# A change to a kernel

A Trainium2 kernel in Tile. Each change is traced through the code before it is run; then its result is given, and at the end why.

## The inputs

From the reference program:

~~~python
D_MODEL = 1024
BATCH = 1
SEQ = 1024
DEPTH = 1
CTX_LEN = 256
GRID_W = 64
CHUNK = 128
ROWS_PER_CHUNK = CHUNK // GRID_W
MIX_W = D_MODEL
S5_W = D_MODEL // 4
GM_W = MIX_W - S5_W
GM_HEAD_DIM = 128
GM_HEADS = GM_W // GM_HEAD_DIM
S5_GROUP = 16
S5_GROUPS = S5_W // S5_GROUP
S5_STATE = 64
IN_COLS = S5_W + 2 * GM_W
N_EXPERTS = 16
CAPACITY_FACTOR = 2
D_FF = 2816
ALPHA = (2.0 * DEPTH) ** 0.25
BETA = (8.0 * DEPTH) ** -0.25
LN_EPS = 1e-6
kernel_name = 'hybrid_gmlp_s5_ecmoe_prefix_dit_block'
_first_inputs = setup_inputs
_narrow_inputs = setup_inputs
~~~

The reference program's inputs, by name, type and shape:

~~~text
x: float32 [1, 1024, 1024]
c: float32 [1, 1024]
ctx: float32 [1, 256, 1024]
c_ctx: float32 [1024]
w_ada: float32 [1, 1024, 6144]
b_ada: float32 [1, 6144]
w_in: float32 [1, 1024, 1792]
gm_ws: float32 [1, 6, 128, 128]
gm_bs: float32 [1, 6, 128]
s5_a_re: float32 [1, 2, 16, 64]
s5_a_im: float32 [1, 2, 16, 64]
s5_log_step: float32 [1, 2, 16]
s5_b_re: float32 [1, 2, 16, 64, 16]
s5_b_im: float32 [1, 2, 16, 64, 16]
s5_c_re: float32 [1, 2, 16, 16, 64]
s5_c_im: float32 [1, 2, 16, 16, 64]
s5_d: float32 [1, 16, 16]
s5_w_glu: float32 [1, 256, 256]
s5_b_glu: float32 [1, 256]
w_out: float32 [1, 1024, 1024]
ln1_g: float32 [1, 1024]
ln1_b: float32 [1, 1024]
w_router: float32 [1, 1024, 16]
moe_w_gate: float32 [1, 16, 1024, 2816]
moe_w_up: float32 [1, 16, 1024, 2816]
moe_w_down: float32 [1, 16, 2816, 1024]
ln2_g: float32 [1, 1024]
ln2_b: float32 [1, 1024]
~~~

## The kernel

This version passes the check below. Parts that the changes do not touch are left out, as marked.

~~~python
import math
from contextlib import ExitStack
import concourse.bass as bass
import concourse.tile as tile
from concourse import mybir
from concourse._compat import with_exitstack
F32 = mybir.dt.float32
F32R = mybir.dt.float32r
BF = mybir.dt.bfloat16
I32 = mybir.dt.int32
AF = mybir.ActivationFunctionType
OP = mybir.AluOpType
PSUM = bass.MemoryType.PSUM
D = 1024
SEQ = 1024
NT = SEQ // 128
E = 16
DFF = 2816
ALPHA = 2.0 ** 0.25
LN_EPS = 1e-6
MAGIC = 12582912.0
PI = math.pi
PPE = 33
PULL0 = 12
PULL1 = 2
PULL2 = 4
AHEAD = 4
SMALL = [("ident", 128), ("combo", 130), ("before", 128), ("cc", 16), ("b_ada", 48), ("gm_bs", 6), ("b_glu", 2),
         ("w_router", 128), ("dcol", 8), ("id2", 16), ("tidx", 8), ("pidx", 1), ("slots", 128)]
def bc(ap, shape):
    return ap.to_broadcast(shape)
class S5:
    def __init__(self, nc, pool, psum, psum_tr, ident, id2, dcol):
        self.nc, self.ps, self.ptr = nc, psum, psum_tr
        self.ident, self.id2, self.dcol = ident, id2, dcol
        self.half = [pool, pool]
    def more(self, pool):
        self.half[1] = pool
    def t(self, name, *shape, tag=None, q=0):
        return self.half[q % 2].tile([128, *shape], F32, name=name, tag=tag or name)
# ... lines 41 to 54 left out
    def cmul(self, o, a, b, t):
        v = self.nc.vector
        v.tensor_tensor(t[0], a[0], b[0], OP.mult)
        v.tensor_tensor(t[1], a[1], b[1], OP.mult)
        v.tensor_tensor(t[2], a[0], b[1], OP.mult)
        v.tensor_tensor(t[3], a[1], b[0], OP.mult)
        v.tensor_tensor(o[0], t[0], t[1], OP.subtract)
        v.tensor_tensor(o[1], t[2], t[3], OP.add)
    def powers(self, out, base, n, t, sq):
# ... lines 64 to 68 left out
        k, i, cur = 2, 0, base
        while k < n:
            nxt = (sq[0][:, :, i:i + 1], sq[1][:, :, i:i + 1])
            self.cmul(nxt, cur, cur, [x[:, :, 0:1] for x in t])
            m = min(k, n - k)
            self.cmul([o[:, :, k:k + m] for o in out], [o[:, :, 0:m] for o in out],
                      [bc(x, [128, 16, m]) for x in nxt], [x[:, :, 0:m] for x in t])
            cur, k, i = nxt, k + m, i + 1
            yield
        return cur
    def flip(self, out, src, n, order):
        for c in range(2):
            o = out[c].rearrange("p (q d r) k -> p q d r k", q=4, d=2)
            s = src[c].rearrange("p (q d r) k -> p q d r k", q=4, d=2)
            for d in range(2):
                x = s[:, :, d, :, 0:n]
                self.nc.vector.tensor_copy(o[:, :, d], x if order[d] > 0 else x[:, :, :, ::-1])
    def load(self, src):
        self.par = self.t("par", 4, 160, tag="z0").rearrange("p a b -> p (a b)")
        self.nc.sync.dma_start(self.par[:, 0:560], src[:, 0:560])
    def load_c(self, src):
        self.pc = self.t("pc", 512)
        self.nc.sync.dma_start(self.pc, src[:, 560:1072])
    def params(self):
# ... lines 93 to 141 left out
        v.tensor_tensor(y, lm, ai, OP.mult)
        v.tensor_tensor(x, x, y, OP.subtract)
        v.tensor_tensor(fi, x, inv, OP.mult)
        yield
        self.bb = (self.t("bbr", 16, 16), self.t("bbi", 16, 16))
        self.bz = (self.t("bzr", 16, 32), self.t("bzi", 16, 32))
        self.cmul(self.bb, (bc(fr[:, :, None], [128, 16, 16]), bc(fi[:, :, None], [128, 16, 16])), (br, bi), t4)
        for i in range(2):
            v.memset(self.bz[i], 0.0)
            for gp in range(2):
                rows = slice(64 * gp, 64 * gp + 64)
                v.tensor_scalar(self.bz[i][rows, :, 16 * gp:16 * gp + 16], self.bb[i][rows], -1.0 if i else 1.0, None,
                                op0=OP.mult)
        yield
# ... lines 156 to 158 left out
        v.tensor_tensor(self.r8, x, x, OP.mult)
        yield from self.powers(pw, [x[:, :, None] for x in lam], 9, t4, sq)
        self.pa = [self.t(f"pa{i}", 16, 9) for i in range(2)]
        self.pb = [self.t(f"pb{i}", 16, 8) for i in range(2)]
# ... lines 163 to 178 left out
        yield
        w8 = yield from self.powers(pw, ph, 16, t4, sq)
        self.eb = [self.t(f"eb{i}", 16, 16) for i in range(2)]
        self.flip(self.eb, pw, 16, (1, -1))
# ... lines 183 to 186 left out
        for c in range(2):
            v.tensor_copy(b16[c], w16[c])
        yield from self.powers(pw, b16, 10, t4, sq)
        self.ea = [self.t(f"ea{i}", 16, 10) for i in range(2)]
        self.flip(self.ea, pw, 10, (1, -1))
    def tmps(self, *shape):
        n = 1
        for s in shape:
            n *= s
        r = []
        for i in range(2):
            x = self.t(f"tmp{i}", 640, tag=f"tmp{i}")[:, 0:n]
            if len(shape) == 3:
                x = x.rearrange("p (a b c) -> p a b c", a=shape[0], b=shape[1])
            elif len(shape) == 2:
                x = x.rearrange("p (a b) -> p a b", a=shape[0])
            r.append(x)
        return r
    def cmul2(self, o, a, b, t, conj=False):
        v = self.nc.vector
        v.tensor_tensor(t[0], a[0], b[0], OP.mult)
        v.tensor_tensor(t[1], a[1], b[1], OP.mult)
        yield
        v.tensor_tensor(o[0], t[0], t[1], OP.add if conj else OP.subtract)
        v.tensor_tensor(t[0], a[0], b[1], OP.mult)
        yield
        v.tensor_tensor(t[1], a[1], b[0], OP.mult)
        v.tensor_tensor(o[1], t[0], t[1], OP.subtract if conj else OP.add)
        yield
    def lift_b(self, q):
        c = slice(4 * q, 4 * q + 4)
        sh = [128, 4, 8, 16]
        self.bl = [self.t(f"bl{i}", 4, 8, 16, tag=f"bp{i}", q=q) for i in range(2)]
        yield from self.cmul2(self.bl, [bc(x[:, c, :, None], sh) for x in self.pb],
                              [bc(x[:, c, None, :], sh) for x in self.bb], self.tmps(4, 8, 16))
    def turn_b(self):
        self.blT = [self.t(f"blT{i}", 4, 128) for i in range(2)]
        for i in range(2):
            ps = self.ptr()
            for k in range(4):
                self.nc.tensor.transpose(ps[:, k * 128:(k + 1) * 128], self.bl[i][:, k].rearrange("p j h -> p (j h)"),
                                         self.ident)
            self.nc.scalar.activation(self.blT[i].rearrange("p c x -> p (c x)"), ps, AF.Copy)
    def lift_c(self, q):
        c = slice(4 * q, 4 * q + 4)
        sh = [128, 4, 9, 16]
        cri = [self.pc[:, 256 * i:256 * i + 256].rearrange("p (c h) -> p c h", h=16) for i in range(2)]
        self.cx = [self.t(f"cx{i}", 4, 9, 16, q=q) for i in range(2)]
        yield from self.cmul2(self.cx, [bc(x[:, c, :, None], sh) for x in self.pa],
                              [bc(x[:, c, None, :], sh) for x in cri], self.tmps(4, 9, 16))
    def phasors(self, q):
        c = slice(4 * q, 4 * q + 4)
        sh = [128, 4, 10, 16]
        e = [self.t(f"e{i}", 4, 160) for i in range(2)]
        yield from self.cmul2([x.rearrange("p c (a b) -> p c a b", a=10) for x in e],
                   [bc(x[:, c, :, None], sh) for x in self.ea], [bc(x[:, c, None, :], sh) for x in self.eb],
                   self.tmps(4, 10, 16))
        self.e = e
    def toeplitz(self, q, dma, tz):
        nc, v = self.nc, self.nc.vector
        t0 = self.t("t0", 2, 16, 16)[0:32]
        ps = self.ptr()
        for d in range(2):
            for r in range(2):
                cc = d * 2 + r
                for i in range(2):
                    nc.tensor.matmul(ps[0:32, cc * 128:(cc + 1) * 128], self.bz[i][:, 4 * q + cc, :],
                                     self.cx[i][:, cc, d:d + 8, :].rearrange("p b h -> p (b h)"),
                                     start=(i == 0), stop=(i == 1))
        x = ps.rearrange("p (d r b h) -> p d r b h", d=2, r=2, b=8)[0:32]
        nc.scalar.activation(t0[:, :, 7:15, :], x[:, 0], AF.Copy)
        nc.scalar.activation(t0[:, :, 0:7, :], x[:, 1, :, 0:7], AF.Copy)
        nc.scalar.activation(t0[:, :, 15, :], x[:, 1, :, 7], AF.Copy)
        yield "pause"
        v.tensor_tensor(t0[:, :, 7], t0[:, :, 7], t0[:, :, 15], OP.add)
        for r in range(2):
            v.scalar_tensor_tensor(t0[:, r, 7, :], self.id2[0:32], self.dcol[0:32, 2 * q + r:2 * q + r + 1],
                                   t0[:, r, 7, :], op0=OP.mult, op1=OP.add)
        yield "pause"
        dma(tz[q], t0.rearrange("p r b h -> p (r b h)"))
        yield "pause"
        yield "pause"
        self.T = self.t("T", 2, 2, 128, q=q)
        for gp in range(2):
            o = tz[q, 16 * gp:16 * gp + 16]
            dma(self.T[:, :, gp], bass.AP(tensor=o.tensor, offset=o.offset, ap=[[16, 8], [512, 16], [256, 2], [1, 128]]))
    def drive(self, q, u, mm):
        nc, v = self.nc, self.nc.vector
        self.z = [self.t(f"z{i}", 4, 160) for i in range(2)]
        ps = []
        for d in range(2):
            for i in range(2):
                p = (self.ptr if d else mm)()
                ps.append(p[:, 0:320].rearrange("p (r n) -> p r n", r=2))
                for r in range(2):
                    for gp in range(2):
                        rows = slice(gp * 64, gp * 64 + 64)
                        g = 4 * q + 2 * r + gp
                        w = self.blT[i][:, d * 2 + r, rows]
                        if d == 0:
                            nc.tensor.matmul(p[rows, r * 160:r * 160 + 160], w, u[:, g, :], start=True, stop=True)
                        else:
                            nc.tensor.matmul(p[rows, r * 160:r * 160 + 128], w, u[:, g, 32:160], start=True,
                                             stop=True)
                            nc.tensor.matmul(p[rows, r * 160 + 128:r * 160 + 160], w, u[:, g, 0:32], start=True,
                                             stop=True)
            yield "pause"
        for d in range(2):
            c = slice(2 * d, 2 * d + 2)
            yield from self.cmul2([x[:, c] for x in self.z], [x[:, c] for x in self.e], ps[2 * d:2 * d + 2],
                                  self.tmps(2, 160), conj=True)
    def scan(self, q):
        v = self.nc.vector
        for i in range(2):
            for c in range(4):
                z = self.z[i][:, c]
                if c >= 2:
                    z = z[:, ::-1]
                if c % 2 == 0:
                    yield
                v.tensor_tensor_scan(z, bc(self.r8[:, 4 * q + c:4 * q + c + 1], [128, 160]), z, 0.0, OP.mult, OP.add)
        self.P = [self.t(f"P{i}", 4, 128, tag=f"bp{i}", q=q) for i in range(2)]
        for d in range(2):
            c = slice(2 * d, 2 * d + 2)
            n = slice(31, 159) if d == 0 else slice(1, 129)
            er, ei = (x[:, c, n] for x in self.e)
            zr, zi = (x[:, c, n] for x in self.z)
            t = self.tmps(2, 128)
            yield
            v.tensor_tensor(t[0], er, zr, OP.mult)
            v.tensor_tensor(t[1], ei, zi, OP.mult)
            v.tensor_tensor(self.P[0][:, c], t[0], t[1], OP.subtract)
            yield
            v.tensor_tensor(t[0], er, zi, OP.mult)
            v.tensor_tensor(t[1], ei, zr, OP.mult)
            v.scalar_tensor_tensor(self.P[1][:, c], t[0], -1.0, t[1], op0=OP.mult, op1=OP.subtract)
    def read(self, q, u, mm, P, T, cx):
        nc = self.nc
        out = [mm(), mm()]
        for r in range(2):
            o = [ps[:, r * 128:(r + 1) * 128] for ps in out]
            for gp in range(2):
                g = 2 * r + gp
                nc.tensor.matmul(o[gp], u[:, 4 * q + g, 32:160], T[:, r, gp, :], start=True, stop=False)
            for d in range(2):
                cc = d * 2 + r
                for i in range(2):
                    for gp in range(2):
                        rows = slice(gp * 64, gp * 64 + 64)
                        nc.tensor.matmul(o[gp], P[i][rows, cc, :],
                                         cx[i][rows, cc, 1 - d:9 - d, :].rearrange("p b h -> p (b h)"),
                                         start=False, stop=(d == 1 and i == 1))
        return [ps[:, 0:256].rearrange("p (r i h) -> p r i h", r=2, i=8) for ps in out]
@with_exitstack
def block_kernel(ctx: ExitStack, tc: tile.TileContext, a: dict, out: bass.AP):
    nc = tc.nc
    v, act, pe, pool = nc.vector, nc.scalar, nc.tensor, nc.gpsimd
    dram = ctx.enter_context(tc.tile_pool(name="dram", bufs=1, space=bass.MemoryType.DRAM))
    K = ctx.enter_context(tc.tile_pool(name="consts", bufs=1))
    S_ = ctx.enter_context(tc.tile_pool(name="slots", bufs=1))
    ctx.enter_context(tc.manual_schedule())
    pp = tc.tile_pool(name="psum", bufs=1, space=PSUM)
    banks = {"pool": pp.__enter__(), "mm": 4, "tr": 2, "ac": 2}
    def bank(name):
        return banks["pool"].tile([128, 512], F32, name=name, bufs=banks[name])
    def mm():
        return bank("mm")
    def trp():
        return bank("tr")
    def acp():
        return bank("ac")
    x_d = a["x"].rearrange("(t p) d -> t p d", p=128)
    mix_d = dram.tile([NT, 128, 768], F32, name="mix_d")
    n2_d = dram.tile([SEQ, D], F32, name="n2_d")
    tz_d = dram.tile([4, 32, 512], F32, name="tz_d")
    g_d = dram.tile([2, D], F32, name="g_d")
    acc_d = dram.tile([SEQ, D], F32, name="acc_d")
# ... lines 364 to 366 left out
    for h in range(1, 6):
        for _ in range(2 if h < 4 else 1):
            ada_at[pair] = len(src)
            src += [a["w_ada"][8 + 2 * pair], a["w_ada"][9 + 2 * pair]]
            pair += 1
        if h < 5:
            w_at[h + 1] = len(src)
            src.append(a["w_in"][h + 2])
    wo_at = len(src)
    src += [a["w_out"][i] for i in (1, 2, 3, 0)]
    n_pre = len(src)
    seq = []
    for e in range(E):
        for n in range(6):
            g = 2 if n < 5 else 1
            b = e * PPE + n * 6
            seq += [(e, n, "g", j, b + j) for j in range(g)]
# ... lines 384 to 388 left out
    raw = {}
    state = {"next": 0}
    def load_next():
        i = state["next"]
        if i >= len(src):
            return
        if i < 8:
            t = S_.tile([128, 2048], F32, name="rawa", tag="big", bufs=8)
        else:
            tag = "raw" if i < n_pre else ("raw", "wh", "wl")[(i - n_pre) % 3]
            t = S_.tile([128, 2048], F32, name="raw", tag=tag, bufs=2)
        nc.sync.dma_start(t, src[i])
        raw[i] = t
        state["next"] = i + 1
    sp = K.tile([128, a["small"].shape[1]], F32, name="sp")
    nc.sync.dma_start(sp, a["small"])
    off = {}
    o = 0
    for name, w in SMALL:
        off[name] = sp[:, o:o + w]
        o += w
    ident, combo, before = off["ident"], off["combo"], off["before"]
    bcol = off["b_ada"].rearrange("p (c o) -> p c o", o=1)
    w_r = off["w_router"].rearrange("p (k e) -> p k e", e=E)
    mhalf = K.tile([128, 8], F32, name="mhalf")
    v.memset(mhalf, -0.5)
    def stats(x, st, mv, rstd, w=512):
        for i in range(x.shape[1] // w):
            v.bn_stats(st[:, i], x[:, i * w:(i + 1) * w])
        v.bn_aggr(mv, st)
        pool.tensor_scalar(rstd, mv[:, 1:2], LN_EPS, None, op0=OP.add)
        pool.tensor_tensor(rstd, rstd, mhalf[:, 0:1], OP.pow)
    def open_pool(name, side=None):
        c = tc.tile_pool(name=name, bufs=1, side=side) if side else tc.tile_pool(name=name, bufs=1)
        return c, c.__enter__()
    def close(c):
        c.__exit__(None, None, None)
    def row_stats(x):
        st = K.tile([128, 2, 6], F32, name="st", bufs=3)
        mv = K.tile([128, 2], F32, name="mv", bufs=3)
        rstd = K.tile([128, 1], F32, name="rstd", bufs=3)
        stats(x, st, mv, rstd)
        return mv, rstd
    pa, A_ = open_pool("s5", "right")
    px, X_ = open_pool("tokens", "right")
    pw, W_ = open_pool("workA")
    s5 = S5(nc, A_, acp, trp, ident, off["id2"], off["dcol"])
    s5.load(a["s5par"])
    items = [("c", t) for t in range(2)] + [("x", t) for t in range(NT)]
    NI = len(items)
    tok, turned, xm = {}, {}, {}
    def tok_load(i):
        if i >= NI:
            return
        kind, t = items[i]
        xt = X_.tile([128, D], F32, name="xt", bufs=3)
        nc.sync.dma_start(xt, x_d[t] if kind == "x" else a["ctx"][t * 128:(t + 1) * 128])
        tok[i] = [xt, None]
    def tok_stats(i):
        if i < NI:
            tok[i][1] = row_stats(tok[i][0])
    def tok_norm(i):
        if i < NI:
            xt, (mv, rstd) = tok[i]
            v.tensor_scalar(xt, xt, mv[:, 0:1], rstd, op0=OP.subtract, op1=OP.mult)
    def tok_turn(i):
        if i >= NI:
            return
        xt = tok.pop(i)[0]
        turned[i] = []
        for half in range(2):
            p = trp()
            for c in range(4):
                k = 4 * half + c
                pe.transpose(p[:, c * 128:(c + 1) * 128], xt[:, k * 128:(k + 1) * 128], ident)
            turned[i].append(p)
    def take(i):
        kind, t = items[i]
        s = slice(t % 2 * 128, t % 2 * 128 + 128)
        return [x[:, :, s] for x in xm[kind, t // 2]]
    def tok_mod(i):
# ... lines 470 to 472 left out
        if t % 2 == 0:
            xm[kind, t // 2] = [S_.tile([128, 8, 256], F32R, name=n, tag="big", bufs=8) for n in ("xmH", "xmL")]
        mod = mod1[:, :, 0 if kind == "x" else 1]
        hi, lo = take(i)
        for half, p in enumerate(turned.pop(i)):
            t = X_.tile([128, 4, 128], F32, name="xmt", bufs=2)
            for c in range(4):
                k = 4 * half + c
                act.activation(t[:, c], p[:, c * 128:(c + 1) * 128], AF.Identity, scale=mod[:, 8 + k:9 + k],
                               bias=mod[:, k:k + 1])
            s = slice(4 * half, 4 * half + 4)
            act.activation(hi[:, s], t, AF.Copy)
            v.tensor_tensor(lo[:, s], t, hi[:, s].bitcast(F32), OP.subtract)
    def ada_piece(i, p):
        t = raw[i].rearrange("p (k n) -> p k n", k=8)
        for r in range(2):
            for c in range(4):
                k = 2 * c + r
                pe.matmul(p[32 * c:32 * c + 32], s_t[:, k, :], t[:, k, :], start=(r == 0), stop=(r == 1),
                          tile_position=(0, 32 * c))
    def ada_pair(i, pl, tag, bufs):
        p = mm()
        ada_piece(i, p[:, 0:256])
        ada_piece(i + 1, p[:, 256:512])
        rows = pl.tile([128, 512], F32, name="arow", tag=tag, bufs=bufs)
        act.activation(rows, p, AF.Copy)
        return rows
    def conv_w(i):
        h = S_.tile([128, 8, 256], F32R, name="wh", bufs=2)
        l = S_.tile([128, 8, 256], F32R, name="wl", bufs=2)
        t = raw[i].rearrange("p (k n) -> p k n", k=8)
        act.activation(h, t, AF.Copy)
        v.tensor_tensor(l, t, h.bitcast(F32), OP.subtract)
        return h, l
    def proj(p, xh, xl, w):
        for k in range(8):
            pe.matmul(p, xh[:, k], w[0][:, k], start=(k == 0), stop=False)
            pe.matmul(p, xh[:, k], w[1][:, k], start=False, stop=False)
            pe.matmul(p, xl[:, k], w[0][:, k], start=False, stop=(k == 7))
    zk = A_.tile([128, 8, 256], F32, name="zk")
    def z_s5(i):
        kind, t = items[i]
        if kind == "c":
            t += 6
        p = mm()
        proj(p[:, 0:256], *take(i), ws5)
        z = X_.tile([128, 256], F32, name="zs5", bufs=2)
        act.activation(z, p[:, 0:256], AF.Copy)
        pool.dma_start(zk[t * 16:(t + 1) * 16], z)
    def by_group(q, t, s):
        act.activation(t[s], zk.rearrange("p j (g h) -> p g j h", h=16)[s, 4 * q:4 * q + 4, ::-1], AF.Copy)
        return t.rearrange("p g j h -> p g (j h)")
    ctx_done, lat_done = [], []
    def s5_flow():
        yield from s5.params()
        while not ctx_done:
            yield "pause"
        U = A_.tile([128, 16, 160], F32, name="U")
        c = slice(96, 128)
        for q2 in range(2):
            zts = [by_group(2 * q2 + q, A_.tile([128, 4, 8, 16], F32, name="zt", tag=f"bp{q}"), c) for q in range(2)]
            yield "pause"
            p = trp()
            for g in range(8):
                pe.transpose(p[:, g * 32:(g + 1) * 32], zts[g // 4][c, g % 4], ident[c, c])
            act.activation(U[:, 8 * q2:8 * q2 + 8, 0:32], p[:, 0:256].rearrange("p (g c) -> p g c", g=8), AF.Copy)
        yield from s5.lift_b(0)
        yield from s5.lift_c(0)
        yield "pause"
        s5.turn_b()
        yield from s5.phasors(0)
        yield "pause"
        yield from s5.toeplitz(0, act.dma_start, tz_d)
        while not lat_done:
            yield "pause"
        for g4 in range(4):
            zt = by_group(g4, H_.tile([128, 4, 8, 16], F32, name="zt", bufs=2), slice(0, 128))
            yield "pause"
            p = trp()
            for g in range(4):
                pe.transpose(p[:, g * 128:(g + 1) * 128], zt[:, g], ident)
            act.activation(U[:, 4 * g4:4 * g4 + 4, 32:160], p.rearrange("p (g c) -> p g c", g=4), AF.Copy)
        yk = A_.tile([128, 8, 256], F32, name="yk", tag="zk")
        yield "pause"
        for q in range(4):
            yield from s5.drive(q, U, acp)
            yield from s5.scan(q)
            now = s5.P, s5.T, s5.cx
            if q < 3:
                yield from s5.lift_b(q + 1)
            yield "pause"
            r = s5.read(q, U, acp, *now)
            for gp in range(2):
                o = yk.rearrange("p i (g h) -> p g i h", g=16)[:, 4 * q + gp:4 * q + 4:2]
                act.activation(o, r[gp], AF.Gelu_apprx_tanh)
            yield
            if q < 3:
                yield from s5.lift_c(q + 1)
                s5.turn_b()
                yield from s5.phasors(q + 1)
                yield "pause"
                yield from s5.toeplitz(q + 1, act.dma_start, tz_d)
        yield "pause"
        gT = A_.tile([128, 2, SEQ], F32, name="gT", tag="U")
        for ch in range(2):
            for b in range(2):
                p = trp()
                for c in range(4):
                    pe.transpose(p[:, c * 128:(c + 1) * 128], yk[:, 4 * b + c, ch * 128:(ch + 1) * 128], ident)
                o = gT[:, ch].rearrange("p (k i) -> p i k", i=8)[:, 4 * b:4 * b + 4]
                act.activation(o, p.rearrange("p (i k) -> p i k", i=4), AF.Copy)
            yield "pause"
        while not heads_last:
            yield "pause"
        sH.append(S_.tile([128, 2, SEQ], F32R, name="sH", tag="wh", bufs=2))
        sL.append(S_.tile([128, 2, SEQ], F32R, name="sL", tag="wl", bufs=2))
        for b in range(2):
            for ch in range(2):
                p = acp()
                s = slice(512 * b, 512 * b + 512)
                for k in range(2):
                    pe.matmul(p, wglu[:, k, ch * 128:(ch + 1) * 128], gT[:, k, s], start=(k == 0), stop=(k == 1))
                sg = H_.tile([128, 512], F32, name="sg", tag="zt", bufs=2)
                act.activation(sg, p, AF.Sigmoid, bias=off["b_glu"][:, ch:ch + 1], scale=1.0)
                v.tensor_tensor(sg, sg, gT[:, ch, s], OP.mult)
                act.activation(sH[0][:, ch, s], sg, AF.Copy)
                v.tensor_tensor(sL[0][:, ch, s], sg, sH[0][:, ch, s].bitcast(F32), OP.subtract)
                yield "pause"
    sH, sL, heads_last = [], [], []
    flow = s5_flow()
    def pull(n):
        for _ in range(n):
            if next(flow, None) == "pause":
                break
    for _ in range(8):
        load_next()
    tok_load(0)
    load_next()
    tok_load(1)
    load_next()
    tok_load(2)
    s5.load_c(a["s5par"])
    s_t = K.tile([128, 8, 32], F32, name="s_t")
    v.memset(s_t, 0.0)
    act.activation(s_t[:, :, 0:2], off["cc"].rearrange("p (k c) -> p k c", c=2), AF.Silu)
    mod1 = K.tile([128, 16, 2], F32, name="mod1")
    mod2 = K.tile([128, 16], F32, name="mod2")
    pull(PULL0)
    tok_stats(0)
    pull(1)
    tok_norm(0)
    tok_stats(1)
    pull(1)
    tok_norm(1)
    cols1 = acp()
    ws = W_.tile([128, 6, 128], F32, name="ws")
    for i in range(0, 8, 2):
        rows = ada_pair(i, X_, "xmt", 2)
        for c in range(4):
            k = 2 * i + c
            pe.matmul(cols1[:, 2 * k:2 * k + 2], rows[:, c * 128:(c + 1) * 128], combo[:, 0:2], start=True, stop=True)
    tok_turn(0)
    tok_load(3)
    c1 = cols1[:, 0:32].rearrange("p (c o) -> p c o", o=2)
    v.tensor_tensor(mod1, c1, bc(bcol[:, 0:16], [128, 16, 2]), OP.add)
    v.tensor_scalar(mod1[:, 8:16], mod1[:, 8:16], 1.0, None, op0=OP.add)
    ws5 = conv_w(8)
# ... lines 640 to 642 left out
    live, stored = {}, []
    def head_a(h, t):
        p = mm()
        proj(p[:, 0:256], *take(t + 2), wc)
        uv = W_.tile([128, 256], F32, name="uv", bufs=4)
        act.activation(uv, p[:, 0:256], AF.Gelu_apprx_tanh)
        st = W_.tile([128, 1, 6], F32, name="hst", bufs=4)
        mv = W_.tile([128, 2], F32, name="hmv", bufs=4)
        rstd = W_.tile([128, 1], F32, name="hrstd", bufs=4)
        stats(uv[:, 128:256], st, mv, rstd, 128)
        live[h, t] = uv, mv, rstd
    def head_n(h, t):
        uv, mv, rstd = live[h, t]
        v.tensor_scalar(uv[:, 128:256], uv[:, 128:256], mv[:, 0:1], rstd, op0=OP.subtract, op1=OP.mult)
    def head_b(h, t):
        uv = live.pop((h, t))[0]
        p = mm()
        pe.matmul(p[:, 0:128], ws[:, h, :], uv[:, 128:256], start=True, stop=True)
        m = W_.tile([128, 128], F32, name="mixu", bufs=4)
        v.scalar_tensor_tensor(m, p[:, 0:128], off["gm_bs"][:, h:h + 1], uv[:, 0:128], op0=OP.add, op1=OP.mult)
        stored.append((mix_d[t, :, h * 128:(h + 1) * 128], m))
    units = [(h, t) for h in range(6) for t in range(NT)]
    NU = len(units)
    def unit(i):
        if i < NU:
            head_a(*units[i])
        if 1 <= i <= NU:
            head_n(*units[i - 1])
        if 3 <= i:
            act.dma_start(*stored.pop(0))
        if 2 <= i <= NU + 1:
            head_b(*units[i - 2])
    arows = {}
    def ada_a(n):
        arows[n] = ada_pair(ada_at[n], H_, "arow", 1)
        load_next()
        load_next()
    def ada_b(n):
        rows = arows.pop(n)
        p = mm()
        if n in (0, 1, 6, 7):
            pe.matmul(p[0:1], combo[:, 0:1], rows, start=True, stop=True)
            act.activation(rows[0:1], p[0:1], AF.Copy)
            act.dma_start(g_d[n // 6:n // 6 + 1, 512 * (n % 2):512 * (n % 2) + 512], rows[0:1])
            return
        for c in range(4):
            pe.matmul(p[:, 2 * c:2 * c + 2], rows[:, c * 128:(c + 1) * 128], combo[:, 0:2], start=True, stop=True)
        j = 4 * (n - 2)
        m = mod2[:, j:j + 4]
# ... lines 692 to 695 left out
    def load_row(i, row, b):
        nc.sync.dma_start(row, bc(g_d[i:i + 1], [128, D]))
        nc.sync.dma_start(b, bc(a["b_ada"][0:1, 2048 + 3072 * i:3072 + 3072 * i], [128, D]))
    wo = {}
    def conv_wo(i):
        t = raw[wo_at + i].rearrange("p (k n) -> p k n", k=2)
        h, l = [S_.tile([128, 2, D], F32R, name=n, tag="big", bufs=8) for n in ("woH", "woL")]
        act.activation(h, t, AF.Copy)
        v.tensor_tensor(l, t, h.bitcast(F32), OP.subtract)
        k = 2 * ((i + 1) % 4)
        wo[k] = h[:, 0], l[:, 0]
        wo[k + 1] = h[:, 1], l[:, 1]
    tok_mod(0)
    for i in range(NI + 1):
# ... lines 710 to 723 left out
        if i == 4:
            ctx_done.append(1)
        if i == NI - 1:
            wn = conv_w(10)
            load_next()
        pull(1 if i < 3 else PULL1)
    lat_done.append(1)
    close(px)
    ph, H_ = open_pool("s5more", "right")
    s5.more(H_)
    wglu = H_.tile([128, 2, 256], F32, name="wglu")
    nc.sync.dma_start(wglu, a["w_glu"])
    n_ada = 0
    for i in range(NT, NU):
# ... lines 738 to 740 left out
        unit(i)
        if h < 4 and t in (0, 3) or h >= 4 and t == 0:
            ada_a(n_ada)
            n_ada += 1
        if n_ada - 1 in arows and t in (1, 4):
            ada_b(n_ada - 1)
        if t == 6 and h + 1 < 6:
            wn = conv_w(w_at[h + 1])
            load_next()
        if h == 5:
            heads_last.append(1)
            if t in (2, 4, 6):
                conv_wo(t // 2 - 1)
                load_next()
        pull(PULL2)
    for i in range(3):
        unit(NU + i)
    for _ in flow:
        pass
    conv_wo(3)
    close(ph)
    close(pa)
    close(pw)
    pb, B_ = open_pool("phaseB")
    lg = K.tile([128, NT, E], F32, name="lg")
    loaded = {}
    def b_load(t):
        ml = B_.tile([128, 768], F32, name="ml", bufs=3)
        nc.sync.dma_start(ml, mix_d[t])
        xt = B_.tile([128, D], F32, name="xr", bufs=3)
        nc.sync.dma_start(xt, x_d[t])
        loaded[t] = ml, xt
    mixT = {}
    def b_tr(t):
        ml = loaded[t][0]
        mh = B_.tile([128, 6, 128], F32R, name="mh", bufs=2)
        mL = B_.tile([128, 6, 128], F32R, name="mL", bufs=2)
        for c0, n in ((0, 4), (4, 2)):
            p = trp()
            for c in range(n):
                pe.transpose(p[:, c * 128:(c + 1) * 128], ml[:, (c0 + c) * 128:(c0 + c + 1) * 128], ident)
            x = p[:, 0:n * 128].rearrange("p (c k) -> p c k", c=n)
            act.activation(mh[:, c0:c0 + n], x, AF.Copy)
            v.tensor_tensor(mL[:, c0:c0 + n], x, mh[:, c0:c0 + n].bitcast(F32), OP.subtract)
        mixT[t] = mh, mL
    live_r, live_n, live_h = {}, {}, {}
    def b_mm(t):
        mh, mL = mixT.pop(t)
        s = slice(t * 128, (t + 1) * 128)
        out = []
        for half in range(2):
            n = slice(512 * half, 512 * half + 512)
            p = mm()
            for i, k in enumerate((2, 3, 4, 5, 6, 7, 0, 1)):
                xh, xl = (sH[0][:, k, s], sL[0][:, k, s]) if k < 2 else (mh[:, k - 2], mL[:, k - 2])
                wh, wl = wo[k]
                pe.matmul(p, xh, wh[:, n], start=(i == 0), stop=False)
                pe.matmul(p, xh, wl[:, n], start=False, stop=False)
                pe.matmul(p, xl, wh[:, n], start=False, stop=(i == 7))
            out.append(p)
        return out
    def b_res(t, half, p):
        if half == 0:
            live_r[t] = [B_.tile([128, D], F32, name="r", bufs=2), None]
        r = live_r[t][0]
        n = slice(512 * half, 512 * half + 512)
        v.tensor_tensor(r[:, n], p[half], g1row[:, n], OP.mult)
        if half:
            v.scalar_tensor_tensor(r, loaded.pop(t)[1], ALPHA, r, op0=OP.mult, op1=OP.add)
            live_r[t][1] = row_stats(r)
    def b_ln(t):
        r, (mv, rstd) = live_r[t]
        v.scalar_tensor_tensor(r, r, mv[:, 0:1], l1g, op0=OP.subtract, op1=OP.mult)
        v.scalar_tensor_tensor(r, r, rstd, l1b, op0=OP.mult, op1=OP.add)
        st = B_.tile([128, D], F32, name="accst", bufs=2)
        act.activation(st, r, AF.Copy, scale=ALPHA)
        pool.dma_start(acc_d[t * 128:(t + 1) * 128], st)
        live_r[t][1] = row_stats(r)
    def b_norm(t):
        r, (mv, rstd) = live_r.pop(t)
        n2 = B_.tile([128, D], F32, name="n2", bufs=2)
        v.tensor_scalar(n2, r, mv[:, 0:1], rstd, op0=OP.subtract, op1=OP.mult)
        pool.dma_start(n2_d[t * 128:(t + 1) * 128], n2)
        live_n[t] = n2
    def b_route_a(t):
        n2 = live_n.pop(t)
        hT = B_.tile([128, 8, 128], F32, name="hT", bufs=2)
        for half in range(2):
            p = trp()
            for c in range(4):
                k = 4 * half + c
                pe.transpose(p[:, c * 128:(c + 1) * 128], n2[:, k * 128:(k + 1) * 128], ident)
            for c in range(4):
                k = 4 * half + c
# ... lines 835 to 837 left out
    def b_route_b(t):
        hT = live_h.pop(t)
        p = acp()
        for k in range(8):
            pe.matmul(p[:, 0:E], hT[:, k], w_r[:, k], start=(k == 0), stop=(k == 7))
        act.activation(lg[:, t], p[:, 0:E], AF.Copy)
    b_load(0)
    g1row = B_.tile([128, D], F32, name="g1row")
    brow = B_.tile([128, D], F32, name="brow")
    load_row(0, g1row, brow)
    b_load(1)
    l1g = B_.tile([128, D], F32, name="l1g")
    l1b = B_.tile([128, D], F32, name="l1b")
    nc.sync.dma_start(l1g, bc(a["lnrows"][0:1], [128, D]))
    nc.sync.dma_start(l1b, bc(a["lnrows"][1:2], [128, D]))
    b_load(2)
    for _ in range(3):
# ... lines 855 to 880 left out
    C_ = ctx.enter_context(tc.tile_pool(name="phaseC", bufs=1))
    banks = {"pool": ctx.enter_context(tc.tile_pool(name="psumC", bufs=1, space=PSUM)), "mm": 3, "tr": 2, "ac": 2,
# ... lines 883 to 885 left out
    mx = C_.tile([128, NT, 1], F32, name="mx")
    aff = C_.tile([128, NT, E], F32, name="aff")
    v.tensor_reduce(mx[:, :, 0], lg, axis=mybir.AxisListType.X, op=OP.max)
    v.tensor_tensor(aff, lg, bc(mx, [128, NT, E]), OP.subtract)
    act.activation(aff, aff, AF.Exp)
    v.tensor_reduce(mx[:, :, 0], aff, axis=mybir.AxisListType.X, op=OP.add)
    v.reciprocal(mx, mx)
    v.tensor_tensor(aff, aff, bc(mx, [128, NT, E]), OP.mult)
    aux = C_.tile([128, NT, E, 5], BF, name="aux")
    res = C_.tile([128, NT, E], F32, name="res")
# ... lines 896 to 903 left out
    slots = off["slots"]
    ones1 = C_.tile([128, 1], BF, name="ones1")
    v.memset(ones1, 1.0)
    route = {}
    def route_flow(e):
        row = C_.tile([128, NT, 128], F32, name="affrow", bufs=1)
# ... lines 910 to 917 left out
        for c in range(NT):
            gt = C_.tile([128, NT + 1, 128], BF, name="gt", bufs=2)
# ... lines 920 to 928 left out
        rk = C_.tile([128, NT], F32, name="rk", bufs=1)
        v.tensor_copy(rk, p[:, 0:NT])
        oh = C_.tile([128, NT, 128], BF, name="oh", bufs=1)
# ... lines 932 to 937 left out
        ax = C_.tile([128, 8], F32, name="ax", bufs=2)
        v.tensor_copy(ax[:, 0:5], p[:, 0:5])
        idx = C_.tile([128, 1], I32, name="idx", bufs=2)
# ... lines 941 to 943 left out
        xg = C_.tile([128, D], F32, name="xg", bufs=1)
# ... lines 945 to 948 left out
        XH = C_.tile([128, 8, 128], F32R, name="XH", bufs=2)
        XL = C_.tile([128, 8, 128], F32R, name="XL", bufs=2)
        for half in range(2):
# ... lines 952 to 955 left out
            t = C_.tile([128, 4, 128], F32, name="xgt", tag="arow", bufs=2)
# ... lines 957 to 967 left out
    def conv_next():
# ... lines 969 to 972 left out
        if (cpos[0] - 1) % 6 < 4:
            h, l = [S_.tile([128, 2048], F32R, name=n, tag="big", bufs=8) for n in ("eh", "el")]
        else:
            h, l = [C_.tile([128, 2048], F32R, name=n, tag="more", bufs=4) for n in ("eh", "el")]
# ... lines 977 to 980 left out
    def hidden_t(n):
        hs = cur.pop(("hid", n))
        nk = 4 if n < 5 else 2
        p = trp()
        for c in range(nk):
            pe.transpose(p[:, c * 128:(c + 1) * 128], hs[:, c * 128:(c + 1) * 128], ident)
        tH = C_.tile([128, 512], F32R, name="tH", bufs=2)
        tL = C_.tile([128, 512], F32R, name="tL", bufs=2)
        act.activation(tH[:, 0:nk * 128], p[:, 0:nk * 128], AF.Copy)
        v.tensor_tensor(tL[:, 0:nk * 128], p[:, 0:nk * 128], tH[:, 0:nk * 128].bitcast(F32), OP.subtract)
        cur["t", n] = tH, tL
# ... lines 992 to 996 left out
    for _ in range(AHEAD - 3):
        conv_next()
    g2row = C_.tile([128, D], F32, name="g2row")
    brow = C_.tile([128, D], F32, name="brow", tag="yt")
# ... lines 1001 to 1004 left out
    for i, (e, n, kind, j, _) in enumerate(seq):
# ... lines 1006 to 1015 left out
        if kind in "gu":
# ... lines 1017 to 1028 left out
            if k == 7 and kind == "g":
                hs = C_.tile([128, 512], F32, name="hs", bufs=2)
# ... lines 1031 to 1036 left out
        else:
# ... lines 1038 to 1051 left out
            if n == 5:
                if e == 0:
                    v.tensor_tensor(g2row, g2row, brow, OP.add)
                yt = C_.tile([128, D], F32, name="yt", bufs=1)
# ... lines 1056 to 1066 left out
    l2g = C_.tile([128, D], F32, name="l2g", tag="affrow")
    l2b = C_.tile([128, D], F32, name="l2b", tag="xg")
# ... lines 1069 to 1073 left out
    for t in range(NT):
        r = S_.tile([128, 2 * D], F32, name="fin", tag="big", bufs=8)[:, 0:D]
# ... lines 1076 to 1078 left out
    for t in range(NT + 1):
        if t < NT:
            st = C_.tile([128, 2, 6], F32, name="fst", bufs=3)
            mv = C_.tile([128, 2], F32, name="fmv", bufs=3)
            rstd = C_.tile([128, 1], F32, name="frstd", bufs=3)
# ... lines 1084 to 1091 left out
def kernel(**inputs):
# ... lines 1093 to 1100 left out
    def kp(w):
        return w.reshape(-1, 128, w.shape[1]).transpose(1, 0, 2)
    def split(w, n):
        p, k, m = w.shape
        return w.reshape(p, k, m // n, n).transpose(2, 0, 1, 3).reshape(m // n, p, k * n)
# ... lines 1106 to 1121 left out
    def cols(m):
        m = m.reshape(2, 4, 2, 2, 64, *m.shape[3:])
        m = _np.moveaxis(m, (3, 4, 1, 0, 2), (0, 1, 2, 3, 4))
        return m.reshape(128, -1)
# ... lines 1126 to 1137 left out
    id2[0:32] = _np.tile(_np.eye(16, dtype=f32), (2, 1))
# ... lines 1139 to 1173 left out
    for name, x in arr.items():
        x = con(x)
        arrays[f"in_{name}"] = x
        args[name] = nc.dram_tensor(f"in_{name}", x.shape, _mybir.dt.from_np(x.dtype), kind="ExternalInput").ap()
    o = nc.dram_tensor("out_0", (1, SEQ, D), _mybir.dt.float32, kind="ExternalOutput").ap()
# ... lines 1179 to 1183 left out
~~~

## The check

Each version is built for the chip and then run in the instruction-level simulator with its race detector on. The run must end, and the outputs must be finite and agree with the reference within bounds. A version can fail by a data race, a semaphore race, a deadlock, NaN or inf, wrong values, a read of memory that it has not written, or a refusal by the build. The simulator fills memory that was never written with NaN and refuses most reads of bytes that still belong to an earlier tile. Tile gives a tile its slot at its first write; tiles of one tag take their slots in the order in which the code first writes them, while other ready work may be reordered; a deadlock over slots is found when the kernel is built.

## Change 1, to the kernel above

~~~diff
--- before.py
+++ after.py
@@ -23,7 +23,7 @@
 PPE = 33
 PULL0 = 12
 PULL1 = 2
-PULL2 = 4
+PULL2 = 2, 2
 AHEAD = 4
 SMALL = [("ident", 128), ("combo", 130), ("before", 128), ("cc", 16), ("b_ada", 48), ("gm_bs", 6), ("b_glu", 2),
          ("w_router", 128), ("dcol", 8), ("id2", 16), ("tidx", 8), ("pidx", 1), ("slots", 128)]
@@ -290,7 +290,7 @@
                                              stop=True)
                             nc.tensor.matmul(p[rows, r * 160 + 128:r * 160 + 160], w, u[:, g, 0:32], start=True,
                                              stop=True)
-            yield "pause"
+        yield "pause"
         for d in range(2):
             c = slice(2 * d, 2 * d + 2)
             yield from self.cmul2([x[:, c] for x in self.z], [x[:, c] for x in self.e], ps[2 * d:2 * d + 2],
@@ -523,11 +523,23 @@
         act.activation(t[s], zk.rearrange("p j (g h) -> p g j h", h=16)[s, 4 * q:4 * q + 4, ::-1], AF.Copy)
         return t.rearrange("p g j h -> p g (j h)")
     ctx_done, lat_done = [], []
-    def s5_flow():
+    ready, read = [], []
+    def lifted(q):
+        yield from s5.lift_b(q)
+        yield from s5.lift_c(q)
+        while q and not scanned[q - 1:]:
+            yield "pause"
+        s5.turn_b()
+        yield from s5.phasors(q)
+        yield "pause"
+        yield from s5.toeplitz(q, act.dma_start, tz_d)
+        ready.append((s5.T, s5.cx))
+    def lift_flow():
         yield from s5.params()
         while not ctx_done:
             yield "pause"
         U = A_.tile([128, 16, 160], F32, name="U")
+        u.append(U)
         c = slice(96, 128)
         for q2 in range(2):
             zts = [by_group(2 * q2 + q, A_.tile([128, 4, 8, 16], F32, name="zt", tag=f"bp{q}"), c) for q in range(2)]
@@ -536,42 +548,44 @@
             for g in range(8):
                 pe.transpose(p[:, g * 32:(g + 1) * 32], zts[g // 4][c, g % 4], ident[c, c])
             act.activation(U[:, 8 * q2:8 * q2 + 8, 0:32], p[:, 0:256].rearrange("p (g c) -> p g c", g=8), AF.Copy)
-        yield from s5.lift_b(0)
-        yield from s5.lift_c(0)
-        yield "pause"
-        s5.turn_b()
-        yield from s5.phasors(0)
-        yield "pause"
-        yield from s5.toeplitz(0, act.dma_start, tz_d)
+        yield from lifted(0)
         while not lat_done:
             yield "pause"
-        for g4 in range(4):
-            zt = by_group(g4, H_.tile([128, 4, 8, 16], F32, name="zt", bufs=2), slice(0, 128))
+        for q in range(1, 4):
+            while len(read) < q - 1:
+                yield "pause"
+            yield from lifted(q)
+    u, scanned = [], []
+    def s5_flow():
+        while not lat_done or not u:
             yield "pause"
-            p = trp()
-            for g in range(4):
-                pe.transpose(p[:, g * 128:(g + 1) * 128], zt[:, g], ident)
-            act.activation(U[:, 4 * g4:4 * g4 + 4, 32:160], p.rearrange("p (g c) -> p g c", g=4), AF.Copy)
+        U = u[0]
+        for q2 in range(2):
+            zts = [by_group(2 * q2 + q, H_.tile([128, 4, 8, 16], F32, name="zt", bufs=2), slice(0, 128))
+                   for q in range(2)]
+            yield "pause"
+            for q in range(2):
+                p = trp()
+                for g in range(4):
+                    pe.transpose(p[:, g * 128:(g + 1) * 128], zts[q][:, g], ident)
+                g4 = 8 * q2 + 4 * q
+                act.activation(U[:, g4:g4 + 4, 32:160], p.rearrange("p (g c) -> p g c", g=4), AF.Copy)
         yk = A_.tile([128, 8, 256], F32, name="yk", tag="zk")
         yield "pause"
         for q in range(4):
+            while len(ready) <= q:
+                yield "pause"
             yield from s5.drive(q, U, acp)
             yield from s5.scan(q)
-            now = s5.P, s5.T, s5.cx
-            if q < 3:
-                yield from s5.lift_b(q + 1)
+            scanned.append(q)
+            P = s5.P
             yield "pause"
-            r = s5.read(q, U, acp, *now)
+            r = s5.read(q, U, acp, P, *ready[q])
+            read.append(q)
             for gp in range(2):
                 o = yk.rearrange("p i (g h) -> p g i h", g=16)[:, 4 * q + gp:4 * q + 4:2]
                 act.activation(o, r[gp], AF.Gelu_apprx_tanh)
             yield
-            if q < 3:
-                yield from s5.lift_c(q + 1)
-                s5.turn_b()
-                yield from s5.phasors(q + 1)
-                yield "pause"
-                yield from s5.toeplitz(q + 1, act.dma_start, tz_d)
         yield "pause"
         gT = A_.tile([128, 2, SEQ], F32, name="gT", tag="U")
         for ch in range(2):
@@ -599,11 +613,12 @@
                 v.tensor_tensor(sL[0][:, ch, s], sg, sH[0][:, ch, s].bitcast(F32), OP.subtract)
                 yield "pause"
     sH, sL, heads_last = [], [], []
-    flow = s5_flow()
-    def pull(n):
-        for _ in range(n):
-            if next(flow, None) == "pause":
-                break
+    flows = [lift_flow(), s5_flow()]
+    def pull(*n):
+        for f, k in zip(flows, n):
+            for _ in range(k):
+                if next(f, None) == "pause":
+                    break
     for _ in range(8):
         load_next()
     tok_load(0)
@@ -752,11 +767,11 @@
             if t in (2, 4, 6):
                 conv_wo(t // 2 - 1)
                 load_next()
-        pull(PULL2)
+        pull(*PULL2)
     for i in range(3):
         unit(NU + i)
-    for _ in flow:
-        pass
+    for _ in flows[1]:
+        pull(9)
     conv_wo(3)
     close(ph)
     close(pa)
~~~

### Trace

1. The diff in order, one line per hunk.
 - `PULL2 = 2, 2`: two step counts per unit instead of one.
 - `drive`: `yield "pause"` moves out of the `d` loop, so four PSUM tiles (two `ac`, two `tr`) are filled before the pause.
 - `lifted(q)` and `lift_flow`: parameters, context part of `U`, and lifts (tags `bp0/bp1`, `tmp0/tmp1`, `cx`, `blT`, `e0/e1`, `t0`, `T`, DRAM `tz_d`) become their own generator.
 - `s5_flow`: latent part of `U`, `zt` taken in pairs, then drive, scan and read; it takes `ready[q]`.
 - `pull(*n)`: steps the two generators in turn.
 - Tail: drains `flows[1]` with `pull(9)` per step.

2. Do the new names exist when read? `u, scanned = [], []` is assigned before any generator runs. `H_` and `s5.more(H_)` come before the unit loop, and `lift_flow` leaves its `lat_done` loop only there. `pull(PULL0)` gives `zip` one count, so only `lift_flow` advances early. The names are sound.

3. Do the four PSUM tiles in `drive` starve? `mm` is `acp` with 2 slots, and `self.ptr` is `trp` with 2 slots. During the pause `lift_flow` could request `trp` in `turn_b` or `toeplitz`, but `while q and not scanned[q - 1:]` holds it until scan(q-1) is emitted. The units take only `mm` banks. Closed.

4. `blT` and `e` have one slot each in `A_`. drive(q-1) reads `blT`, and drive and scan(q-1) read `self.e`. Replacement comes only in `turn_b` and `phasors`, after `scanned.append(q)`. That gate closes the question for both.

5. Tags `bp0/bp1` in `A_` run: context `zt`, bl(0), P(0), bl(2), P(2). bl(2) is written after `len(read) < q - 1` goes false, so read(0) has already been emitted with P(0). In `H_` the order is bl(1), P(1), bl(3), P(3), and bl(3) waits for read(1). P(q) follows `turn_b(q)`, because drive(q) needs `ready[q]`. `cx` and `T` alternate pools by parity with the same gate, and `ready[q]` keeps the right handles. These close.

6. `zt` in `H_`, bufs=2: the first pair is transposed before the second pair is written, and `tr` has two banks. `yk` on tag `zk` follows all four `by_group` reads in the same generator, and the context ones came earlier. Closed.

7. What of the scratch `tmp0/tmp1`? `tmps` calls `self.t(f"tmp{i}", 640, tag=f"tmp{i}")` with the default `q=0`, so the tiles always come from `half[0] = A_`, opened with `bufs=1`. Each tag has one slot. `cmul2` writes `t[0]` and `t[1]`, yields, reads both and rewrites `t[0]`, yields, rewrites `t[1]`, reads both, yields. A scratch pair is live across two yields. With one generator nothing else called `tmps` in that gap. Now there are two generators. Does any gate keep them apart? `lifted` runs `lift_b(q)` and `lift_c(q)` before its `scanned` test, so neither is excluded from overlapping drive and scan(q-1).

8. First trips by hand. `params` and `powers` are partly left out, so the moment `ready[0]` is filled is not fixed by the print. Suppose `s5_flow` is already waiting in `while len(ready) <= q`. Call the pull in which `toeplitz(0)` ends k.
 - Pull k, lift step 1: the `T` DMAs, `ready.append`, then directly lift_b(1) to its first yield. Step 2: second yield.
 - Pull k, s5: drive(0) matmuls, pause.
 - Pull k+1, lift: lift_b(1) ends at its third yield; lift_c(1) calls `tmps(4, 9, 16)`, writes `t[0]` and `t[1]`, yields.
 - Pull k+1, s5: drive's `cmul2` calls `tmps(2, 160)`, and VectorE writes its `t[0]`.
 - Pull k+2, lift: lift_c(1) resumes with `o[0] = t[0] - t[1]` on the old pair.

9. Could an early `ready[0]` avoid this? Then lift_b(1) and lift_c(1) may finish while `U` is being built. The middle trip removes the escape. After scan(0) `s5_flow` pauses; in the next pull lift emits `turn_b` and part of `phasors(1)`, while s5 emits read(0), yields once, and waits for `ready[1]`. `phasors(1)` and the `toeplitz(1)` pauses take several more pulls. When `ready[1]` is appended, `read` already holds 0, so the same generator step enters lift_b(2). The pattern of step 8 repeats with lift_c(2) against drive(1). The overlap exists whatever the length of `params`. The last lift, q=3, meets drive(2) likewise.

10. What happens at the collision? The drive scratch needs the only `tmp0` slot at its first write. That slot is released after all accesses to the lift_c pair, and three of its groups (the subtract, the later multiplies, the final add) are emitted later on VectorE. The kernel runs under `ctx.enter_context(tc.manual_schedule())`, so the emitted order is taken as the engine's order. So instructions behind the blocked write cannot overtake it. The write waits for the release, the release waits for a subtract behind the write: a cycle on one engine.

11. Would free reordering dissolve it? The lift_c remainder depends on nothing in drive, so a scheduler free to move it could. The entered manual schedule speaks against that. No overwrite arises, since the slot is not handed over before release.

12. The tail: `for _ in flows[1]: pull(9)` steps both generators, and any missed value there is "pause" or empty. The loop ends, because each wait list is filled by the other generator or, before the tail, by the main code. It matters less than step 10.

13. Weighing: tags `bp`, `cx`, `T`, `blT`, `e` and the PSUM banks are gated. The one-slot scratch shared by two interleaved generators is not, and the overlap is reached on every timing of `params`. The forecast is a slot deadlock found at the build; the remaining doubt is whether the schedule may hoist the lift instructions.

Verdict before the run: it deadlocks (chance of passing: 10 in 100).

### Result

The version deadlocked.

~~~text
DeadlockException: Deadlock detected!
Tile raw_1953 (needed by I-1954, InstDMACopy from kernel.py::400) is waiting for a slot of tag 'raw' (without tag= or offset=, a tile's tag is its name) of pool 'slots' (bufs=2); all of that tag's slots are held by raw_1766, raw_1768.
Tile tmp0_1903 (needed by I-1905, InstTensorTensor from kernel.py::207) is waiting for a slot of tag 'tmp0' (without tag= or offset=, a tile's tag is its name) of pool 's5' (bufs=1); all of that tag's slots are held by tmp0_1899.
If the tiles on a line above must be live at the same time, raise bufs= for their tag or give some of them another tag.
  line 1194, in kernel: with _tile.TileContext(nc) as tc:
~~~

## Trying a fix

Steps 7, 8 and 10 found it: I-1905 at line 207, the first write in `cmul2`, wants one-slot `tmp0` for tmp0_1903 while tmp0_1899 is half used. The `raw` wait likely follows. `scan` has the same slip. Each scratch pair must finish between yields; separate pairs cost space.

~~~diff
--- before.py
+++ after.py
@@ -207,8 +207,6 @@
         v.tensor_tensor(t[0], a[0], b[0], OP.mult)
         v.tensor_tensor(t[1], a[1], b[1], OP.mult)
-        yield
         v.tensor_tensor(o[0], t[0], t[1], OP.add if conj else OP.subtract)
         v.tensor_tensor(t[0], a[0], b[1], OP.mult)
-        yield
         v.tensor_tensor(t[1], a[1], b[0], OP.mult)
         v.tensor_tensor(o[1], t[0], t[1], OP.subtract if conj else OP.add)
@@ -312,10 +310,9 @@
             er, ei = (x[:, c, n] for x in self.e)
             zr, zi = (x[:, c, n] for x in self.z)
+            yield
             t = self.tmps(2, 128)
-            yield
             v.tensor_tensor(t[0], er, zr, OP.mult)
             v.tensor_tensor(t[1], ei, zi, OP.mult)
             v.tensor_tensor(self.P[0][:, c], t[0], t[1], OP.subtract)
-            yield
             v.tensor_tensor(t[0], er, zi, OP.mult)
             v.tensor_tensor(t[1], ei, zr, OP.mult)
~~~

Every printed `tmps` pair is now written and read for the last time within one generator step, so the next pair waits only for instructions already emitted. Arithmetic and SBUF use stay the same. Each `cmul2` yields once instead of three times, which moves both flows forward in the unit loop; the `ready`, `scanned`, `read` and `heads_last` gates do not count steps. The remaining risk is a second slot cycle hidden behind this one, or a left-out line. Chance of passing: 84 in 100.

The patched version passed the check.

The build and the simulated run both pass, which confirms that holding a scratch pair across a yield was the fault; the patched version was not run on a chip. The patch cures it and keeps the two generators, but gives up switch points inside `cmul2` and `scan`. The removed yield in `scan` and the moved `self.tmps(2, 128)` were not tested alone. That `raw` was only a consequence fits the pass, though no run isolates it.

## Why change 1 failed

The message shows the wait: a tile waits while all slots of its tag are held. A holder is released only after its last use. If that use is emitted behind the waiting write on one in-order engine, neither can proceed. Before the change a single generator emitted the lifts, `drive` and `scan` in series, so a yield inside `cmul2` let no other scratch user in.

On a chip. The build stops while the instructions are being ordered, so no program exists and nothing reaches a chip.

The trace in hindsight. The forecast was right, and steps 7 and 8 decided it. Step 10 rested on an inference about `manual_schedule()`. The result settles the doubt in step 11: the rest of the lift was not moved ahead of the blocked write. The claim in step 9 that later trips collide too was not run. The trace did not spell out that `scan` also holds a pair across a yield, which the patched version changes as well.

To carry over. When one generator under a manual schedule is split into two that are stepped in turn, check every one-slot scratch tag that both use: no tile of it may still have accesses to emit, on an engine that the waiting write holds up, after a yield at which the other generator can write its own.
